# A change to a kernel

A Trainium2 kernel in Tile for eight cores. Each change is traced through the code before it is run; then its result is given, and at the end why.

## The inputs

From the reference program:

~~~python
D_MODEL = 1024
BATCH = 1
SEQ = 1024
DEPTH = 2
CHUNK = 64
N_MIXERS = 2
EPS = 1e-6
GM_BLOCK = 128
GM_HEADS = 8
GM_WIDTH = 2 * D_MODEL
GM_HEAD_DIM = GM_WIDTH // GM_HEADS
HG_EXPAND = 128
HG_HEADS = D_MODEL // HG_EXPAND
HG_KEY = HG_EXPAND
HG_VAL = D_MODEL // HG_HEADS
FFN_HIDDEN = 2816
CONV_WIDTH = 3
N_A = (DEPTH + 1) // 2
N_B = DEPTH // 2
kernel_name = "hybrid_gmlp_hgrn2_convffn_adaln"
_drawn_inputs = setup_float32
def setup_float32(seed: int = 0) -> dict:
    key = jax.random.key(0)
    ks = jax.random.split(key, 20)
    nrm = jax.random.normal
    f32 = jnp.float32
    D, F2 = D_MODEL, 2 * FFN_HIDDEN
    return {
        "x": nrm(ks[0], (BATCH, SEQ, D), f32),
        "c": nrm(ks[1], (BATCH, D), f32),
        "gm_w_in": nrm(ks[2], (N_A, D, 2 * GM_WIDTH), f32) * D ** -0.5,
        "gm_ln_g": 1.0 + 0.02 * nrm(ks[3], (N_A, GM_WIDTH), f32),
        "gm_ln_b": 0.02 * nrm(ks[4], (N_A, GM_WIDTH), f32),
        "gm_w_s": nrm(ks[5], (N_A, GM_HEADS, GM_BLOCK, GM_BLOCK), f32) * GM_BLOCK ** -0.5,
        "gm_b_s": 1.0 + 0.1 * nrm(ks[6], (N_A, GM_HEADS, GM_BLOCK), f32),
        "gm_w_out": nrm(ks[7], (N_A, GM_WIDTH, D), f32) * GM_WIDTH ** -0.5,
        "hg_w_in": nrm(ks[8], (N_B, D, 4 * D), f32) * D ** -0.5,
        "hg_lb": 0.5 * nrm(ks[9], (N_B, D), f32),
        "hg_gn_g": 1.0 + 0.02 * nrm(ks[10], (N_B, D), f32),
        "hg_w_out": nrm(ks[11], (N_B, D, D), f32) * D ** -0.5,
        "ffn_w_up": nrm(ks[12], (DEPTH, D, F2), f32) * D ** -0.5,
        "ffn_conv_w": nrm(ks[13], (DEPTH, CONV_WIDTH, F2), f32) * CONV_WIDTH ** -0.5,
        "ffn_conv_b": 0.02 * nrm(ks[14], (DEPTH, F2), f32),
        "ffn_w_down": nrm(ks[15], (DEPTH, FFN_HIDDEN, D), f32) * FFN_HIDDEN ** -0.5,
        "norm_g": 1.0 + 0.02 * nrm(ks[16], (DEPTH, 2, D), f32),
        "ada_w": nrm(ks[17], (DEPTH, D, 6 * D), f32) * D ** -0.5,
        "ada_b": 0.02 * nrm(ks[18], (DEPTH, 6 * D), f32),
        "final_g": 1.0 + 0.02 * nrm(ks[19], (D,), f32),
    }
def setup_float32(seed=0):
    import zlib
    import numpy as np
    out = dict(_drawn_inputs(seed))
    spreads = {}
    factors = {'gm_ln_g': 17.845,
     'gm_ln_b': 17.808,
     'hg_gn_g': 103.918,
     'ffn_conv_b': 21.807,
     'final_g': 24.319,
     'gm_b_s': 2.735}
    for name, (base, spread) in spreads.items():
        noise = np.random.default_rng([zlib.crc32(name.encode()), seed]).standard_normal(out[name].shape)
        drawn = base * np.exp(spread * noise) if base else spread * noise
        out[name] = __import__('jax').numpy.asarray(drawn.astype(out[name].dtype))
    for name, factor in factors.items():
        out[name] = (out[name] * factor).astype(out[name].dtype)
    return out
def setup_inputs():
    return {k: jnp.asarray(v).astype(jnp.bfloat16) for k, v in setup_float32(0).items()}
~~~

## The kernel

This version passes the check below. Parts that the changes do not touch are left out, as marked.

~~~python
import ml_dtypes
import numpy as np
import concourse.bass as bass
from concourse import mybir
from concourse.libnrt import CoreAddress, logical_to_physical_core_id
from concourse.replica_groups import get_dma_mask_from_physical
AF = mybir.ActivationFunctionType
ALU = mybir.AluOpType
F32 = mybir.dt.float32
BF = mybir.dt.bfloat16
ENG = mybir.EngineType
EPS = 1e-6
P = 128
T = 64
CORES = [list(range(8))]
LEVELS = [64, 32, 16, 8, 4, 2, 1]
LNEXP = "natural_log_exp_and_others"
def input_shard_spec():
    return {}
def _tables():
    t = np.arange(P)
    cum = np.zeros((P, 8, P), np.float32)
# ... lines 23 to 36 left out
    mask.append(np.eye(P, dtype=np.float32))
# ... lines 38 to 41 left out
def kernel(tc, ins, outs):
# ... lines 43 to 48 left out
    V = nc.vector
    G = nc.gpsimd
# ... lines 51 to 57 left out
    ):
        def bank(name):
            return ps.tile([P, 512], F32, name=name, tag="mm", bufs=5)
        def bank_bf(name):
            return ps.tile([P, 1024], BF, name=name, tag="mm", bufs=5)
        def bank_acc(name):
            return ps.tile([P, 512], F32, name=name, tag="acc", bufs=3)
        recent = []
        sync_dep = mybir.DependencyInfo(mybir.DependencyClass.Sync, mybir.DependencyReason.DATA)
        def wload(dst, src, depth=3, after=None):
            i = nc.sync.dma_start(out=dst, in_=src)
            if len(recent) >= depth:
                tc.add_manual_dep(i.ins, recent[-depth].ins.name, sync_dep)
            if after is not None:
                tc.add_manual_dep(i.ins, after.ins.name, sync_dep)
            recent.append(i)
            return i
        row = lambda ap, n: ap.rearrange("(r p) -> r p", p=P)
        tabs = const.tile([P, 1792], BF, name="tabs")
        vecA = const.tile([P, P], BF, name="vecA")
        vecB = const.tile([1, P], BF, name="vecB")
        vec2 = const.tile([48, P], BF, name="vec2")
        V.memset(vecA[:], 0.0)
        vecM = const.tile([12, P], BF, name="vecM")
# ... lines 82 to 88 left out
        def load_ada(name, l, c0, n):
            t = wts.tile([P, 8, n], BF, name=name, tag="ada0a" if n == 256 else "ada")
            src = ins["ada_w"][l].rearrange("(kt p) c -> p kt c", p=P)
            m = 2 if n == 256 else 4
            def pieces(a, b, depth, after=None):
                for h in range(a, b):
                    k = slice(h * 8 // m, (h + 1) * 8 // m)
                    wload(t[:, k, :], src[:, k, bass.ds(pid * n + c0, n)], depth=depth, after=after)
            return t, pieces
# ... lines 98 to 100 left out
        x_tok = const.tile([P, 1024], BF, name="x_tok", tag="two")
# ... lines 102 to 105 left out
        gm_in = wts.tile([P, 8, 2, 256], BF, name="gm_in", tag="win")
        src_gm = ins["gm_w_in"][0].rearrange("(kt p) (s c) -> p kt s c", p=P, s=2)
        def load_gm(s, after=None):
            for z in range(2):
                wload(gm_in[:, z * 4:z * 4 + 4, s, :], src_gm[:, z * 4:z * 4 + 4, s, bass.ds(pid * 256, 256)], depth=9,
                      after=after)
# ... lines 112 to 114 left out
        ws_n = gm.tile([P, P], BF, name="ws_n")
        lng = gm.tile([P, 256], BF, name="lng")
        lnb = gm.tile([P, 256], BF, name="lnb")
        bs1 = gm.tile([1, P], BF, name="bs1")
        V.memset(vec2[:], 0.0)
        def small_loads():
            gd = nc.sync.dma_start
            gd(out=ws_n[:], in_=ins["gm_w_s"][0, bass.ds(pid, 1)].rearrange("o n m -> n (o m)"))
            gd(out=bs1[:], in_=ins["gm_b_s"][0, bass.ds(pid, 1), :])
            gd(out=lng[:], in_=ins["gm_ln_g"][0:1, bass.ds(pid * 256, 256)].to_broadcast([P, 256]))
            gd(out=lnb[:], in_=ins["gm_ln_b"][0:1, bass.ds(pid * 256, 256)].to_broadcast([P, 256]))
        def late_loads():
            gd = nc.sync.dma_start
            gd(out=vecB[0:1, :], in_=ins["hg_gn_g"][0:1, bass.ds(pid * 128, 128)])
            cw = ins["ffn_conv_w"].rearrange("l j (h c) -> (l j h) c", h=2)
            cb = ins["ffn_conv_b"].rearrange("l (h c) -> (l h) c", h=2)
            for t in range(3):
                sz = 128 if t < 2 else 96
                sl = bass.ds(pid * 352 + t * 128, sz)
                gd(out=vec2[t * 16:t * 16 + 12, :sz], in_=cw[:, sl])
                gd(out=vec2[t * 16 + 12:t * 16 + 16, :sz], in_=cb[:, sl])
# ... lines 136 to 138 left out
        def big(name):
            return wts.tile([P, 8, 1024], BF, name=name, tag="w16", bufs=6)
        def load_kt(name, ap, k0, after=None):
            t = big(name)
            src = ap.rearrange("(kt p) c -> p kt c", p=P)
            for k in range(8):
                wload(t[:, k, :], src[:, k0 + k, :], after=after)
            return t
        def load_up(l, after=None):
            t = wts.tile([P, 8, 2, 352], BF, name=f"up{l}", tag="up")
            src = ins["ffn_w_up"][l].rearrange("(kt p) (h c) -> p kt h c", p=P, h=2)
            for h in range(2):
                for z in range(2):
                    wload(t[:, z * 4:z * 4 + 4, h, :], src[:, z * 4:z * 4 + 4, h, bass.ds(pid * 352, 352)], after=after)
            return t
        def load_down(l, i, after=None):
            src = ins["ffn_w_down"][l].rearrange("(r q) c -> q r c", q=352)
            sz = 128 if i < 2 else 96
            t = big(f"down{l}_{i}")
            for h in range(8):
                wload(t[:sz, h, :], src[i * 128:i * 128 + sz, h, :], after=after)
            return t
        ones = const.tile([P, P], BF, name="ones")
        V.memset(ones[:], 1.0)
        inv_d = const.tile([P, P], BF, name="inv_d")
        V.memset(inv_d[:], 1.0 / 1024)
        inv_h = const.tile([P, P], BF, name="inv_h")
        V.memset(inv_h[:], 1.0 / 128)
        epsc = const.tile([P, 1], F32, name="epsc")
        V.memset(epsc[:], EPS)
        zeros = const.tile([P, 512], BF, name="zeros")
        V.memset(zeros[:], 0.0)
        def warm(n):
            p = bank("warm")
            for _ in range(n):
                mm_(p[:], lhsT=ones[:], rhs=zeros[:], start=True, stop=True)
        mhalf = const.tile([P, 4], F32, name="mhalf")
        V.memset(mhalf[:], -0.5)
        nc.scalar.preload_act_table(AF.Silu)
        cT = const.tile([P, P], F32, name="cT")
        pt = bank_bf("pt_c")
        nc.tensor.transpose(pt[:, 0:P], vecA[:], ident)
        cond = const.tile([P, 8], BF, name="cond")
        act(cond[:], pt[:, 40:48], AF.Silu)
        V.tensor_copy(out=cT[:, 0:32], in_=pt[:, 0:32])
        mT = const.tile([P, 12], F32, name="mT")
        nc.scalar.preload_act_table_set(LNEXP)
        xs = []
        for h in range(2):
# ... lines 188 to 191 left out
            xT = actp.tile([P, 8, T], F32, name=f"xT{h}", tag=f"xT{h}", bufs=2)
# ... lines 193 to 199 left out
        V.tensor_copy(out=mT[:], in_=pt[:, 0:12])
# ... lines 201 to 203 left out
        def gains(l, s):
            g = const.tile([P, 8], F32, name=f"gs{l}{s}")
            V.scalar_tensor_tensor(out=g[:], in0=modv[l, 3 * s + 1], scalar=1.0,
                                   in1=cT[:, (l * 2 + s) * 8:(l * 2 + s) * 8 + 8], op0=ALU.add, op1=ALU.mult)
            gsv[l, s] = g
        def modulation(l, w, c0, nt, brow, name):
# ... lines 210 to 214 left out
            mloc = const.tile([P, nt], F32, name=f"ml_{name}")
            V.tensor_tensor(out=mloc[:], in0=pm[:, 0:nt], in1=mT[:, brow:brow + nt], op=ALU.add)
            mall = const.tile([P, 8, nt], F32, name=f"ma_{name}")
# ... lines 218 to 225 left out
        def bc(v, n=8):
            return v.unsqueeze(2).to_broadcast([P, n, T])
        def sumsq_mm(sq, name):
            ss = bank(f"ss_{name}")
            for d in range(8):
                mm_(ss[:, 0:T], lhsT=inv_d[:], rhs=sq[:, d, :], start=(d == 0), stop=(d == 7))
            return ss
        def rstd_act(ss, h, name):
            ln = actp.tile([P, T], F32, name=f"ln_{name}", tag=f"ln{h}")
            act(ln[:], ss[:, 0:T], AF.Ln, bias=epsc[:])
            rstd = actp.tile([P, T], F32, name=f"rstd_{name}", tag=f"rstd{h}")
            act(rstd[:], ln[:], AF.Exp, scale=-0.5)
            return rstd
        def squares(x, h, name):
            sq = actp.tile([P, 8, T], BF, name=f"sq_{name}", tag=f"sq{h}")
            for q in range(4):
                act(sq[:, 2 * q:2 * q + 2, :], x[:, 2 * q:2 * q + 2, :], AF.Square)
            return sq
        def pool_op(f):
            with tc.issue_after(sent[-1].ins):
                f()
        hps = [[actp.tile([P, 2, 8, T], BF, name=f"hp{h}{g}") for g in range(4)] for h in range(2)]
        def hk(h, k):
            return hps[h][k // 2][:, k % 2]
        def send(cc, h, g, hh, sem):
            n = cc.remote_dma_broadcast_einops(hps[h][g][:], hh[:, 2 * g:2 * g + 2, :], remote_sem=sem,
                                               repeat="R p d f -> S p d R f")
            sent.append(cc.last_trigger)
            cc.wait_inc(sem, n, acquire=[hps[h][g][:]])
        def modulated(h, xg, row, gain, shift, name, emit):
            hh = actp.tile([P, 8, T], BF, name=f"h_{name}", tag=f"h{h}")
            def product(g):
                sl = slice(2 * g, 2 * g + 2)
                by = row[:].unsqueeze(1).to_broadcast([P, 2, T]) if row is not None else bc(gain[:, sl], 2)
                V.tensor_tensor(out=xg[:, sl, :], in0=xg[:, sl, :], in1=by, op=ALU.mult)
# ... lines 261 to 267 left out
        def norm_start(h, l, s, name, on=lambda f: f(V)):
            sq = squares(xs[h], h, name)
            xg = actp.tile([P, 8, T], F32, name=f"xg_{name}", tag=f"xg{h}")
            on(lambda e: e.tensor_tensor(out=xg[:], in0=xs[h][:], in1=bc(gsv[l, s][:]), op=ALU.mult))
            return sq, xg
        def norm(h, l, s, name, begun=None):
            sq, xg = begun or norm_start(h, l, s, name)
            rstd = rstd_act(sumsq_mm(sq, name), h, name)
            with tc.collective(replica_groups=CORES, shared_outs=[t[:] for t in hps[h]], sems=4) as cc:
                modulated(h, xg, rstd, None, modv[l, 3 * s], name, lambda g, hh: send(cc, h, g, hh, cc.sems[g]))
        def acc_pair(name):
            return [bank_acc(f"{name}{g}") for g in range(2)]
        def residual(h, acc, l, s, name, dt=F32):
            xn = actp.tile([P, 8, T], dt, name=f"x_{name}", tag=f"xT{h}", bufs=2)
            m = modv[l, 3 * s + 2]
            for d in range(8):
                V.scalar_tensor_tensor(out=xn[:, d, :], in0=acc[d // 4][:, (d % 4) * T:(d % 4 + 1) * T],
                                       scalar=m[:, d:d + 1], in1=xs[h][:, d, :], op0=ALU.mult, op1=ALU.add)
            xs[h] = xn
        def proj(acc, w, r, first, last, sz=P, hook=None, at=0):
            order = [(k, d) for g in range(2) for k in range(8) for d in range(4 * g, 4 * g + 4)]
            if last:
                order = [(k, d) for d in range(8) for k in range(8)]
            for n, (k, d) in enumerate(order):
                if hook and n == at:
                    hook()
                mm_(acc[d // 4][:, (d % 4) * T:(d % 4 + 1) * T], lhsT=w[:sz, k, d * 128:(d + 1) * 128], rhs=r(k),
                    start=(first and n in (0, 32)), stop=(last and k == 7), skip_group_check=True)
# ... lines 296 to 303 left out
        with tc.collective(replica_groups=CORES, shared_outs=[t[:] for h in range(2) for t in hps[h]], sems=8) as cc:
            for h in range(2):
                xg = actp.tile([P, 8, T], F32, name=f"xg_g{h}", tag=f"xg{h}")
# ... lines 307 to 310 left out
                modulated(h, xg, None, gsv[0, 0], modv[0, 0], f"g{h}",
                          lambda g, hh: send(cc, h, g, hh, cc.sems[4 * h + g]))
        small_loads()
        late_loads()
        ada0b_go(2, 4, 3, sent[-1])
        wsT = gm.tile([P, P], BF, name="wsT")
        v2T = const.tile([P, 48], F32, name="v2T")
        def setup_gm():
            pw = bank_bf("pw")
            nc.tensor.transpose(pw[:, 0:P], ws_n[:], ident)
            V.tensor_copy(out=wsT[:], in_=pw[:, 0:P])
            V.memset(wsT[64:128, 0:64], 0.0)
        mixb = gm.tile([P, 256], BF, name="mixb")
        def setup_bias():
            pb = bank("pb")
            for j in range(2):
                mm_(pb[:, j * 128:(j + 1) * 128], lhsT=lnb[:, j * 128:(j + 1) * 128], rhs=wsT[:], start=True, stop=False)
                mm_(pb[:, j * 128:(j + 1) * 128], lhsT=ones[0:1, :], rhs=bs1[:], start=False, stop=True)
            V.tensor_copy(out=mixb[:], in_=pb[:, 0:256])
        def setup_rest():
            pt = bank_bf("pt_vec")
            nc.tensor.transpose(pt[:, 0:1], vecB[:], ident[0:1, 0:1])
            V.tensor_copy(out=cT[:, 40:41], in_=pt[:, 0:1])
            pt2 = bank_bf("pt_vec2")
            nc.tensor.transpose(pt2[:, 0:48], vec2[:], ident[0:48, 0:48])
            V.tensor_copy(out=v2T[:], in_=pt2[:, 0:48])
        vvs = [gm.tile([P, 4, 256], F32, name=f"vv{h}") for h in range(2)]
        uTs = [gm.tile([P, 2, 512], BF, name=f"uT{h}") for h in range(2)]
        stalls = [gm.tile([P, 8, 4, 2], F32, name=f"stall{h}") for h in range(2)]
        rts = [gm.tile([P, 8, P], BF, name=f"rt{h}") for h in range(2)]
        def gm_v(h):
            vv = vvs[h]
            st = gm.tile([P, 4, 2], F32, name=f"st{h}")
            bn = gm.tile([P, 4, 6], F32, name=f"bn{h}")
            pv = [bank(f"pv{h}{z}") for z in range(2)]
            order = [(b, k) for g in range(4) for b in range(4) for k in (2 * g, 2 * g + 1)]
            if h:
                order = [(b, k) for b in range(4) for k in range(8)]
            for b, k in order:
                mm_(pv[b // 2][:, (b % 2) * 256:(b % 2 + 1) * 256], lhsT=hk(h, k)[:, 2 * b:2 * b + 2, :],
                    rhs=gm_in[:, k, 1, :], start=(k + b % 2 == 0), stop=(k == 7), skip_group_check=True)
            for z in range(2):
                act(vv[:, 2 * z:2 * z + 2, :].rearrange("p a b -> p (a b)"), pv[z][:], AF.Gelu)
            for b in range(4):
                V.bn_stats(out=bn[:, b, :], in_=vv[:, b, :])
            for b in range(4):
                V.bn_aggr(out=st[:, b, :], in_=bn[:, b, :])
            with tc.collective(replica_groups=CORES, shared_outs=[stalls[h][:]], sems=1) as cc:
                n = cc.remote_dma_broadcast_einops(stalls[h][:].rearrange("p r b t -> p r (b t)"),
                                                   st[:].rearrange("p b t -> p (b t)"),
                                                   remote_sem=cc.sems[0], repeat="R p f -> S p R f")
                sent.append(cc.last_trigger)
                cc.wait_inc(cc.sems[0], n, acquire=[stalls[h][:]])
        def gm_u(h, j):
            pu = bank(f"pu{h}{j}")
            for k in range(8):
                mm_(pu[:], lhsT=gm_in[:, k, 0, j * 128:(j + 1) * 128], rhs=hk(h, k), start=(k == 0), stop=(k == 7))
            act(uTs[h][:, j, :], pu[:], AF.Gelu)
        mixes = [{}, {}]
        def gm_stats(h):
            S = stalls[h][:].rearrange("p r b t -> p b t r")
            acc = gm.tile([P, 4, 2], F32, name=f"sta{h}")
            V.tensor_reduce(out=acc[:], in_=S, op=ALU.add, axis=mybir.AxisListType.X)
            mu = gm.tile([P, 4], F32, name=f"mu{h}")
            V.tensor_single_scalar(mu[:], acc[:, :, 0], 0.125, op=ALU.mult)
            dv = gm.tile([P, 4, 8], F32, name=f"dv{h}")
            V.tensor_tensor(out=dv[:], in0=S[:, :, 0, :], in1=mu[:].unsqueeze(2).to_broadcast([P, 4, 8]),
                            op=ALU.subtract)
            V.tensor_tensor(out=dv[:], in0=dv[:], in1=dv[:], op=ALU.mult)
            d2 = gm.tile([P, 4], F32, name=f"d2{h}")
            V.tensor_reduce(out=d2[:], in_=dv[:], op=ALU.add, axis=mybir.AxisListType.X)
            V.tensor_tensor(out=d2[:], in0=d2[:], in1=acc[:, :, 1], op=ALU.add)
            V.tensor_scalar(out=d2[:], in0=d2[:], scalar1=0.125, scalar2=EPS, op0=ALU.mult, op1=ALU.add)
            rs = gm.tile([P, 4], F32, name=f"rsv{h}")
            pool_op(lambda: G.tensor_tensor(out=rs[:], in0=d2[:], in1=mhalf[:], op=ALU.pow))
            mixes[h].update(mu=mu, rs=rs)
        def gm_centre(h):
            vn = gm.tile([P, 4, 256], BF, name=f"vn{h}")
            for b in range(4):
                V.scalar_tensor_tensor(out=vn[:, b, :], in0=vvs[h][:, b, :], scalar=mixes[h]["mu"][:, b:b + 1],
                                       in1=lng[:], op0=ALU.subtract, op1=ALU.mult)
            mixes[h]["vn"] = vn
        def gm_weights(h):
            w = gm.tile([P, 4, P], BF, name=f"wsr{h}")
            V.tensor_tensor(out=w[:], in0=wsT[:].unsqueeze(1).to_broadcast([P, 4, P]),
                            in1=mixes[h]["rs"][:].unsqueeze(2).to_broadcast([P, 4, P]), op=ALU.mult)
            mixes[h]["w"] = w
        def gm_mix(h):
            vn, w = mixes[h]["vn"], mixes[h]["w"]
            gT = gm.tile([P, 8, 2, T], BF, name=f"gT{h}")
            for j in range(2):
                pS = bank(f"pS{h}{j}")
                mm_(pS[:], lhsT=ident, rhs=mixb[:, j * 128:(j + 1) * 128].unsqueeze(1).to_broadcast([P, 4, P]),
                    start=True, stop=False, skip_group_check=True)
# ... lines 405 to 407 left out
                V.tensor_tensor(out=gT[:, :, j, :], in0=pS[:].rearrange("p (s t) -> p s t", t=T),
                                in1=uTs[h][:, j, :].rearrange("p (s t) -> p s t", t=T), op=ALU.mult)
            with tc.collective(replica_groups=CORES, shared_outs=[rts[h][:]], sems=1) as cc:
                n = cc.remote_dma_broadcast_einops(rts[h][:], gT[:].rearrange("p s j t -> p s (j t)"),
                                                   remote_sem=cc.sems[0], rearrange="R p S f -> S p R f")
                sent.append(cc.last_trigger)
                cc.wait_inc(cc.sems[0], n, acquire=[rts[h][:]])
        def gm_out(h, part, acc, hook=None, at=0):
            r = rts[h][:].rearrange("p r (j t) -> p (r j) t", j=2)
            proj(acc, w_out[part], lambda k: r[:, part * 8 + k, :], part == 0, part == 1, hook=hook, at=at)
        gm_v(0)
        setup_gm()
# ... lines 420 to 432 left out
        gm_stats(1)
        gm_mix(0)
        gm_centre(1)
        gm_weights(1)
        gm_u(1, 1)
        gm_mix(1)
        setup_rest()
        gains(0, 1)
        acA = acc_pair("acA_gm")
        gm_out(0, 0, acA)
        gm_out(0, 1, acA)
        residual(0, acA, 0, 0, "r0A")
        nc.scalar.preload_act_table_set(LNEXP)
        acB = acc_pair("acB_gm")
        gm_out(1, 0, acB, hook=lambda: norm(0, 0, 1, "f0A"), at=40)
        gm_out(1, 1, acB)
        residual(1, acB, 0, 0, "r0B")
        ada1_go(2, 4, 3, sent[-1])
        begun = norm_start(1, 0, 1, "f0B")
        gm_pool.__exit__(None, None, None)
        early = {}
        def up_mm(l, up, h, i, idle=0):
            sz = 128 if i < 2 else 96
            pz = [bank(f"z{l}{h}{i}{s}") for s in range(2)]
            for _ in range(idle):
                mm_(pz[0][:], lhsT=ones[:], rhs=zeros[:], start=True, stop=True)
            order = [(s, k) for s in range(2) for k in range(8)]
            if i == 0:
                order = [(s, k) for k in range(8) for s in range(2)]
            for s, k in order:
                mm_(pz[s][:sz, :], lhsT=up[:, k, s, i * 128:i * 128 + sz], rhs=hk(h, k), start=(k == 0), stop=(k == 7))
            return pz
        def up_tile(l, up, h, i, s, hook=None, at=3):
            sz = 128 if i < 2 else 96
            p = bank(f"z{l}{h}{i}{s}")
            for k in range(8):
                if hook and k == at:
                    hook()
                mm_(p[:sz, :], lhsT=up[:, k, s, i * 128:i * 128 + sz], rhs=hk(h, k), start=(k == 0), stop=(k == 7))
            return p
        early[0, 0] = up_mm(0, up0, 0, 0)
        halo = const.tile([P, 6, 2], F32, name="halo")
        edge = const.tile([P, 6, 2], F32, name="edge")
        V.memset(halo[:], 0.0)
        v2 = v2T[:].rearrange("p (i c) -> p i c", c=16)
        def edges(l):
            taps = [v2[:, :, l * 6 + 2 * j:l * 6 + 2 * j + 2].unsqueeze(3) for j in range(2)]
            e, f = (t[:].rearrange("p (i s) t -> p i s t", s=2) for t in (edge, halo))
            V.tensor_tensor(out=e, in0=f, in1=taps[0].to_broadcast([P, 3, 2, 2]), op=ALU.mult)
            V.tensor_tensor(out=f[..., 0:1], in0=f[..., 1:2], in1=taps[1], op=ALU.mult)
            V.tensor_tensor(out=e[..., 0:1], in0=e[..., 0:1], in1=f[..., 0:1], op=ALU.add)
        def conv_start(l, h, i, pz, cv):
            sz = 128 if i < 2 else 96
            w = [[v2[:sz, i, l * 6 + 2 * j + s:l * 6 + 2 * j + s + 1] for j in range(3)] for s in range(2)]
            ts = []
            for s, a in enumerate(pz):
                t = cv(f"cv{h}{i}{s}")
                act(t[:sz], a[:sz], AF.Identity, bias=v2[:sz, i, 12 + 2 * l + s:13 + 2 * l + s], scale=w[s][2])
                ts.append(t)
            def tap(n):
                for s, a in enumerate(pz):
                    V.scalar_tensor_tensor(out=ts[s][:sz, n:], in0=a[:sz, :512 - n], scalar=w[s][2 - n],
                                           in1=ts[s][:sz, n:], op0=ALU.mult, op1=ALU.add)
                    if h == 0 and n == 2:
                        V.tensor_copy(out=halo[:sz, i * 2 + s, :], in_=a[:sz, 510:512])
                    if h == 1 and n == 2:
                        V.tensor_tensor(out=ts[s][:sz, 0:2], in0=ts[s][:sz, 0:2], in1=edge[:sz, i * 2 + s, :],
                                        op=ALU.add)
                return ts
            tap(1)
            return lambda: tap(2)
        def conv(l, h, i, pz, cv):
            return conv_start(l, h, i, pz, cv)()
        def ffn(l, up, start_loads, gate, mid, after, join):
            with tc.sbuf_pool(name=f"ffn{l}", bufs=1) as fp:
                rT = [[fp.tile([P, 8, T], BF, name=f"rT{h}{i}") for i in range(3)] for h in range(2)]
                def cv(name):
                    return fp.tile([P, 512], F32, name=name, tag="cv", bufs=4)
                def up_half(h, pre={}):
                    with tc.collective(replica_groups=CORES, shared_outs=[t[:] for t in rT[h]], sems=3) as cc:
                        for i in range(3):
                            sz = 128 if i < 2 else 96
                            tg, tv = pre[i] if i in pre else conv(l, h, i, early.pop((h, i), None) or up_mm(l, up, h, i), cv)
                            ge = fp.tile([P, 512], BF, name=f"ge{h}{i}", tag="ge", bufs=2)
                            act(ge[:sz], tg[:sz], AF.Gelu)
                            g = fp.tile([P, 8, T], BF, name=f"gg{h}{i}", tag="gg", bufs=4)
                            mul = lambda e: e.tensor_tensor(out=g[:sz].rearrange("p a b -> p (a b)"), in0=ge[:sz],
                                                            in1=tv[:sz], op=ALU.mult)
                            if i < 2:
                                pool_op(lambda: mul(G))
                            else:
                                mul(V)
                            n = cc.remote_dma_broadcast_einops(rT[h][i][:sz], g[:sz], remote_sem=cc.sems[i],
                                                               rearrange="R p S f -> S p R f")
                            sent.append(cc.last_trigger)
                            cc.wait_inc(cc.sems[i], n, acquire=[rT[h][i][:]])
                pre = join(cv)
# ... lines 530 to 538 left out
                nc.scalar.preload_act_table_set(LNEXP)
                def down_part(h, i, acc, hook=None, at=0):
                    sz = 128 if i < 2 else 96
                    proj(acc, loads[i], lambda k: rT[h][i][:sz, k, :], i == 0, i == 2, sz, hook, at)
                acA = acc_pair(f"acA_f{l}")
                for i in range(3):
# ... lines 545 to 547 left out
                down_part(1, 0, acB)
                down_part(1, 1, acB, hook=lambda: after(0), at=14)
                down_part(1, 2, acB)
                residual(1, acB, l, 1, f"rf{l}B", BF if l else F32)
                after(1)
        hg_in = wts.tile([P, 8, 4, 128], BF, name="hg_in", tag="win")
        spare = []
        def loads0(go):
            r = [load_down(0, i, after=go) for i in range(3)]
            spare.append(r[1])
            wload(tabs[:, 128:1792], table[:, 128:1792])
            src = ins["hg_w_in"][0].rearrange("(kt p) (s c) -> p kt s c", p=P, s=4)
            for s in (1, 2, 0, 3):
                wload(hg_in[:, :, s, :], src[:, :, s, bass.ds(pid * 128, 128)])
            return r
        def mid0():
            modulation(1, ada1, 0, 6, 6, "1")
        def tok_major(h, s, make=bank):
            p = make(f"pt{h}{s}")
            for g in range(4):
                for b in range(4):
                    for k in (2 * g, 2 * g + 1):
                        mm_(p[:, b * 128:(b + 1) * 128], lhsT=hk(h, k)[:, 2 * b:2 * b + 2, :], rhs=hg_in[:, k, s, :],
                            start=(k + b == 0), stop=(k == 7), skip_group_check=True)
            return p
        abs_ = {}
        def gate_floor(h, pf, pool, tag):
            abs_[h] = pool.tile([P, 512], F32, name=f"ab{h}", tag=tag)
            V.tensor_single_scalar(abs_[h][:], pf[:], -60.0, op=ALU.max)
        def early_f():
            gate_floor(0, tok_major(0, 1), wts, "ada0a")
        def to_hg(h):
            begun = norm_start(h, 1, 0, f"hg{h}")
            if h:
                early_f()
            norm(h, 1, 0, f"hg{h}", begun)
        def to_f0(cv):
            ts = conv(0, 0, 0, early.pop((0, 0)), cv)
            norm(1, 0, 1, "f0B", begun)
            return {0: ts}
        ffn(0, up0, loads0, sent[-3], mid0, to_hg, to_f0)
        with tc.sbuf_pool(name="hg", bufs=1) as hg:
            def flat(ap):
                return ap.rearrange("p a b -> p (a b)")
            def pair(name, shape, dt=BF, bufs=2):
                return [hg.tile(shape, dt, name=f"{name}{h}", tag=name, bufs=bufs) for h in range(2)]
            gsil = pair("gsil", [P, 512])
            lf = pair("lf", [P, 4, P])
            kt = pair("kt", [P, 4, P])
            vt = pair("vt", [P, 4, P])
            kq = [hg.tile([P, 1024], BF, name=f"kq{h}") for h in range(2)]
            kT = [t[:, 0:512] for t in kq]
            qs = [t[:, 512:1024] for t in kq]
            E = [wts.tile([P, 8, 512], BF, name="EA", tag="ada"), hg.tile([P, 8, 512], BF, name="EB")]
            stb = pair("stb", [P, 4, P])
            ro = pair("ro", [P, 8, T])
            st = wts.tile([P, 8, P], F32, name="st", tag="ada0a")
            def feat_major(h, s, make=bank, hook=None, at=3):
                p = make(f"pqg{h}{s}")
                for k in range(8):
                    if hook and k == at:
                        hook()
                    mm_(p[:], lhsT=hg_in[:, k, s, :], rhs=hk(h, k), start=(k == 0), stop=(k == 7))
                return p
            def gates(h):
                ab = abs_[h]
                act(ab[:], ab[:], AF.Exp, scale=-1.0)
                act(flat(lf[h][:]), ab[:], AF.Ln, bias=1.0)
                act(ab[:], flat(lf[h][:]), AF.Exp, scale=-1.0)
            def keys(h):
                V.tensor_scalar(out=flat(kt[h][:]), in0=abs_[h][:], scalar1=-1.0, scalar2=1.0, op0=ALU.mult,
                                op1=ALU.add)
            def floor(p, dst):
                V.tensor_single_scalar(dst, p[:], -60.0, op=ALU.max)
            def sigmoid(h, s, dst):
                e = const.tile([P, 512], F32, name=f"sg{h}{s}", tag="two")
                act(e[:], dst, AF.Exp, scale=-1.0)
                act(e[:], e[:], AF.Ln, bias=1.0)
                r = hg.tile([P, 512], BF, name=f"sgb{h}{s}", tag="sgb", bufs=2)
                act(r[:], e[:], AF.Exp, scale=-1.0)
                return r
            def expo_mm(h, c):
                pe = [bank(f"pe{h}{c}{g}") for g in range(2)]
                for g in range(2):
                    mm_(pe[g][:], lhsT=lf[h][:, c, :], rhs=m_cum[:, g * 4:g * 4 + 4, :], start=True, stop=True)
                def rest():
                    for g in range(2):
                        act(E[h][:, g * 4:g * 4 + 4, c * 128:(c + 1) * 128],
                            pe[g][:].rearrange("p (l t) -> p l t", l=4), AF.Exp, scale=-1.0)
                return rest
            def expo(h, c):
                expo_mm(h, c)()
            dec = [hg.tile([P, 4], F32, name=f"dec{h}") for h in range(2)]
            khat = {}
            def transp(h):
                pk = ps.tile([P, 1024], BF, name=f"pk{h}", tag="mm" if h else "acc", bufs=5 if h else 3)
                for c in range(4):
                    nc.tensor.transpose(pk[:, c * 128:(c + 1) * 128], kt[h][:, c, :], ident)
                V.tensor_copy(out=kT[h], in_=pk[:, 0:512])
            def decays(h):
                psf = bank(f"psf{h}")
                mm_(psf[:], lhsT=m_suf, rhs=lf[h][:], start=True, stop=True)
                ptot = bank(f"ptot{h}")
                for c in range(4):
                    mm_(ptot[:, c:c + 1], lhsT=lf[h][:, c, :], rhs=ones[:, 0:1], start=True, stop=True)
                kh = khat[h] = hg.tile([P, 4, P], BF, name=f"khat{h}", tag="khat")
                act(flat(kh[:]), psf[:], AF.Exp, scale=-1.0)
                act(dec[h][:], ptot[:, 0:4], AF.Exp, scale=-1.0)
                pool_op(lambda: G.tensor_tensor(out=kh[:], in0=kh[:], in1=kt[h][:], op=ALU.mult))
            def states_mm(h):
                pkv = (bank if h else bank_acc)(f"pkv{h}")
                for c in range(4 - h):
                    mm_(pkv[:, c * 128:(c + 1) * 128], lhsT=khat[h][:, c, :], rhs=vt[h][:, c, :],
                        start=True, stop=True)
                return pkv
            def advance(h, c, pkv):
                n = h * 4 + c
                src = pkv[:, c * 128:(c + 1) * 128]
                if n == 0:
                    V.tensor_copy(out=st[:, 1, :], in_=src)
                elif n < 7:
                    V.scalar_tensor_tensor(out=st[:, n + 1, :], in0=st[:, n, :], scalar=dec[h][:, c:c + 1],
                                           in1=src, op0=ALU.mult, op1=ALU.add)
                if c == 2:
                    c0 = 1 - h
                    pool_op(lambda: G.tensor_copy(out=stb[h][:, c0:, :], in_=st[:, h * 4 + c0:h * 4 + 4, :]))
            def halves(ap, b):
                return ap.rearrange("p (n two b) -> p n two b", two=2, b=b)
            def scale(h, z, a=0, b=7):
                ts = slice(z * 256, (z + 1) * 256)
                f = kq[h][:, z * 256:z * 256 + 1]
                for n in range(a, b):
                    w = LEVELS[n]
                    e = E[h][:, n, ts].rearrange("p (n two b) -> p n two b", two=2, b=w)
                    v = bass.AP(f.tensor, f.offset, [f.ap[0], (2 * w, 128 // w), (512 + w, 2), (1, w)])
                    V.tensor_tensor(out=e, in0=e, in1=v, op=ALU.mult)
                if b == 7:
                    pool_op(lambda: G.tensor_tensor(out=E[h][:, 7, ts], in0=E[h][:, 7, ts], in1=qs[h][:, ts], op=ALU.mult))
            def top(h, make, idle=0):
                pl = make(f"pl{h}")
                for _ in range(idle):
                    mm_(pl[:], lhsT=ones[:], rhs=zeros[:], start=True, stop=True)
                for c in range(4):
                    o = c * 128
                    mm_(pl[0:T, c * T:(c + 1) * T], lhsT=E[h][:, 0, o:o + T], rhs=E[h][:, 0, o + T:o + 128],
                        start=True, stop=True)
                w = hg.tile([T, 4, T], BF, name=f"w64{h}", tag="w64")
                act(flat(w[:]), pl[0:T, 0:4 * T], AF.Copy)
                return w
            def scores_mm(h, c, make=bank):
                cs = slice(c * 128, (c + 1) * 128)
                pc = make(f"pc{h}{c}")
                for n, b in enumerate(LEVELS):
                    if n:
                        mm_(pc[:, (n - 1) * T:n * T], lhsT=E[h][:, n, cs], rhs=halves(E[h][:, n, cs], b)[:, :, 1, :],
                            start=True, stop=True)
                mm_(pc[:, 384:512], lhsT=kT[h][:, cs], rhs=qs[h][:, cs], start=True, stop=True)
                return pc
            def scores(h, c, pc):
                W = hg.tile([P, 512], BF, name=f"W{h}{c}", tag="W", bufs=4)
                V.tensor_tensor(out=W[:], in0=pc[:], in1=m_msk, op=ALU.mult)
                return W
            def outs_mm(h, c, W, w64, po):
                o = po[:, c * 128:(c + 1) * 128]
                mm_(o, lhsT=vt[h][:, c, :], rhs=W[:, 384:512], start=(c == 0), stop=False, skip_group_check=True)
                mm_(o[:, T:], lhsT=vt[h][0:T, c, :], rhs=w64[:, c, :], start=False, stop=False, skip_group_check=True)
                for n, b in enumerate(LEVELS):
                    if n:
                        mm_(halves(o, b)[:, :, 1, :], lhsT=vt[h][:, c, :], rhs=W[:, (n - 1) * T:n * T],
                            start=False, stop=(n == 6 and h + c == 0), skip_group_check=True)
            def carry_mm(h, po):
                for c in range(1 - h, 4):
                    mm_(po[:, c * 128:(c + 1) * 128], lhsT=stb[h][:, c, :], rhs=E[h][:, 7, c * 128:(c + 1) * 128],
                        start=False, stop=True, skip_group_check=True)
            def gnorm(h, po):
                sq = hg.tile([P, 512], BF, name=f"sqo{h}", tag="khat")
                act(sq[:], po[:], AF.Square)
                def rest():
                    pss = bank(f"pss{h}")
                    mm_(pss[:], lhsT=inv_h[:], rhs=sq[:], start=True, stop=True)
                    og = hg.tile([P, 8, T], BF, name=f"og{h}", tag="kt", bufs=2)
                    V.scalar_tensor_tensor(out=flat(og[:]), in0=po[:], scalar=cT[:, 40:41], in1=gsil[h][:],
                                           op0=ALU.mult, op1=ALU.mult)
                    rs = hg.tile([P, 512], F32, name=f"rs{h}", tag="rs")
                    act(rs[:], pss[:], AF.Ln, bias=epsc[:])
                    act(rs[:], rs[:], AF.Exp, scale=-0.5)
                    V.tensor_tensor(out=flat(og[:]), in0=flat(og[:]), in1=rs[:], op=ALU.mult)
                    with tc.collective(replica_groups=CORES, shared_outs=[ro[h][:]], sems=1) as cc:
                        n = cc.remote_dma_broadcast_einops(ro[h][:], og[:], remote_sem=cc.sems[0],
                                                           rearrange="R p S f -> S p R f")
                        sent.append(cc.last_trigger)
                        cc.wait_inc(cc.sems[0], n, acquire=[ro[h][:]])
                return rest
            go = sent[-5]
            hg_out = load_kt("hg_out", ins["hg_w_out"][0], 0, after=go)
            up1 = load_up(1)
            down1 = [big(f"down1_{i}") for i in range(3)]
            def load_down1(a, b, after=None):
                src = ins["ffn_w_down"][1].rearrange("(r q) c -> q r c", q=352)
                for n in range(a, b):
                    i, h = divmod(n, 8)
                    sz = 128 if i < 2 else 96
                    wload(down1[i][:sz, h, :], src[i * 128:i * 128 + sz, h, :], after=after)
            load_down1(0, 4)
            def silu(dst, r, e):
                e.tensor_tensor(out=dst, in0=dst, in1=r[:], op=ALU.mult)
            def values(h):
                p = tok_major(h, 2, bank_acc)
                def rest():
                    V.tensor_copy(out=flat(vt[h][:]), in_=p[:])
                return rest
            gates(0)
            floor(feat_major(0, 0), qs[0])
            keys(0)
            expo(0, 0)
            r = sigmoid(0, 0, qs[0])
            silu(qs[0], r, V)
            expo(0, 1)
            vc = values(0)
            transp(0)
            vc()
            scale(0, 0)
            floor(feat_major(0, 3), gsil[0][:])
            expo(0, 2)
            expo(0, 3)
            decays(0)
            r0 = sigmoid(0, 3, gsil[0][:])
            pool_op(lambda: silu(gsil[0][:], r0, G))
            scale(0, 1)
            gate_floor(1, tok_major(1, 1), hg, "rs")
            w64 = top(0, bank_acc)
            gates(1)
            pcs = [scores_mm(0, c) for c in range(2)]
            pkv = states_mm(0)
            pcs += [scores_mm(0, c) for c in range(2, 4)]
            Ws = []
            for c in range(4):
                Ws.append(scores(0, c, pcs[c]))
                advance(0, c, pkv)
            po = bank_acc("po0")
            for c in range(2):
                outs_mm(0, c, Ws[c], w64, po)
            expo(1, 0)
            for c in range(2, 4):
                outs_mm(0, c, Ws[c], w64, po)
            ex = expo_mm(1, 1)
            carry_mm(0, po)
            keys(1)
            fin = gnorm(0, po)
            ex()
            pq = feat_major(1, 0, bank, fin)
            transp(1)
            floor(pq, qs[1])
            expo(1, 2)
            expo(1, 3)
            r = sigmoid(1, 0, qs[1])
            silu(qs[1], r, V)
            decays(1)
            scale(1, 0)
            load_down1(4, 11, sent[-1])
            acA = acc_pair("acA_hg")
            proj(acA, hg_out, lambda k: ro[0][:, k, :], True, True)
            residual(0, acA, 1, 0, "rhA")
            begun = norm_start(0, 1, 1, "f1A")
            scale(1, 1, 0, 3)
            pg = feat_major(1, 3, bank_acc, lambda: norm(0, 1, 1, "f1A", begun), 5)
            load_down1(11, 19, sent[-1])
            pcs = [scores_mm(1, c) for c in range(2)]
            vc = values(1)
            scale(1, 1, 3)
            w64 = top(1, bank)
            Ws = [scores(1, c, pcs[c]) for c in range(2)]
            vc()
            floor(pg, gsil[1][:])
            Ws += [scores(1, c, scores_mm(1, c, bank_acc)) for c in range(2, 4)]
            r1 = sigmoid(1, 3, gsil[1][:])
            pool_op(lambda: silu(gsil[1][:], r1, G))
            z = up_mm(1, up1, 0, 0)
            pkv = states_mm(1)
            for c in range(3):
                advance(1, c, pkv)
            cvs = wts.tile([P, 4, 512], F32, name="cvs", tag="ada")
            tap = conv_start(1, 0, 0, z, lambda n: cvs[:, int(n[-1]), :])
            po = bank_acc("po1")
            for c in range(4):
                outs_mm(1, c, Ws[c], w64, po)
            carry_mm(1, po)
            fin = gnorm(1, po)
            z = [up_tile(1, up1, 0, 1, 0, fin)]
            load_down1(19, 24, sent[-1])
            pre = {0: tap()}
            z.append(up_tile(1, up1, 0, 1, 1))
            tap = conv_start(1, 0, 1, z, lambda n: cvs[:, 2 + int(n[-1]), :])
            acB = acc_pair("acB_hg")
            proj(acB, hg_out, lambda k: ro[1][:, k, :], True, True)
        def to_f1(cv):
            residual(1, acB, 1, 0, "rhB")
            begun = norm_start(1, 1, 1, "f1B")
            early[0, 2] = [up_tile(1, up1, 0, 2, 0, lambda: norm(1, 1, 1, "f1B", begun), 5)]
            early[0, 2].append(up_tile(1, up1, 0, 2, 1))
            pre[1] = tap()
            return pre
        fin_pool = tc.sbuf_pool(name="fin", bufs=1)
        fin = fin_pool.__enter__()
        grow = fin.tile([T, 1024], BF, name="grow")
        nc.sync.dma_start(out=grow[:], in_=ins["final_g"][:].unsqueeze(0).to_broadcast([T, 1024]))
        def final_start(h, pt):
            x = xs[h]
            sq = squares(x, h, f"fin{h}")
            pss = bank(f"ss_fin{h}")
            for d in range(8):
                nc.tensor.transpose(pt[0:T, d * 128:(d + 1) * 128], x[:, d, :], ident)
            for d in range(8):
                mm_(pss[0:T, 0:1], lhsT=sq[:, d, :], rhs=inv_d[:, 0:1], start=(d == 0), stop=(d == 7))
            rstd = fin.tile([T, 2], F32, name=f"rstd_fin{h}")
            act(rstd[:, 0:1], pss[0:T, 0:1], AF.Ln, bias=epsc[0:T])
            act(rstd[:, 1:2], rstd[:, 0:1], AF.Exp, scale=-0.5)
            return rstd
        to_root = []
        def final_send(h, pt, rstd):
            y = fin.tile([T, 1024], BF, name=f"y{h}")
            yall = (hg_out, spare[0])[h][0:T]
            dst = out[0, h * 512:(h + 1) * 512, :].rearrange("(r p) d -> p r d", p=T)
            sl = [slice(g * 256, (g + 1) * 256) for g in range(4)]
            if h == 0:
                to_root.append(tc.collective(replica_groups=CORES, shared_outs=[hg_out[:], spare[0][:]], sems=8))
                to_root.append(to_root[0].__enter__())
            cc = to_root[1]
            for g in range(4):
                V.scalar_tensor_tensor(out=y[:, sl[g]], in0=pt[0:T, sl[g]], scalar=rstd[:, 1:2], in1=grow[:, sl[g]],
                                       op0=ALU.mult, op1=ALU.mult)
            for arm in tc.SwitchCoreId([ENG.Pool]):
                rank = arm.logical % 8
# ... lines 881 to 889 left out
            for g in range(4):
                nc.sync.dma_start(out=dst[:, :, sl[g]], in_=yall[:, :, sl[g]])
        def final(h):
            pt = bank_bf(f"py{h}")
            final_send(h, pt, final_start(h, pt))
        ffn(1, up1, lambda go: down1, None, lambda: None, final, to_f1)
        to_root[0].__exit__(None, None, None)
        fin_pool.__exit__(None, None, None)
~~~

## The check

Each version is built for the chip and then run in the instruction-level simulator with its race detector on. The run must end, and the outputs must be finite and agree with the reference within bounds. A version can fail by a data race, a semaphore race, a deadlock, NaN or inf, wrong values, a read of memory that it has not written, or a refusal by the build. The simulator fills memory that was never written with NaN and refuses most reads of bytes that still belong to an earlier tile. Tile gives a tile its slot at its first write; tiles of one tag take their slots in the order in which the code first writes them, while other ready work may be reordered; a deadlock over slots is found when the kernel is built.

## Change 1, to the kernel above

~~~diff
--- before.py
+++ after.py
@@ -451,7 +451,7 @@
         begun = norm_start(1, 0, 1, "f0B")
         gm_pool.__exit__(None, None, None)
         early = {}
-        def up_mm(l, up, h, i, idle=0):
+        def up_mm(l, up, h, i, idle=0, hook=None):
             sz = 128 if i < 2 else 96
             pz = [bank(f"z{l}{h}{i}{s}") for s in range(2)]
             for _ in range(idle):
@@ -459,7 +459,9 @@
             order = [(s, k) for s in range(2) for k in range(8)]
             if i == 0:
                 order = [(s, k) for k in range(8) for s in range(2)]
-            for s, k in order:
+            for n, (s, k) in enumerate(order):
+                if hook and n == 8:
+                    hook()
                 mm_(pz[s][:sz, :], lhsT=up[:, k, s, i * 128:i * 128 + sz], rhs=hk(h, k), start=(k == 0), stop=(k == 7))
             return pz
         def up_tile(l, up, h, i, s, hook=None, at=3):
@@ -619,19 +621,20 @@
                                 op1=ALU.add)
             def floor(p, dst):
                 V.tensor_single_scalar(dst, p[:], -60.0, op=ALU.max)
-            def sigmoid(h, s, dst):
+            def sigmoid_start(h, s, dst):
                 e = const.tile([P, 512], F32, name=f"sg{h}{s}", tag="two")
                 act(e[:], dst, AF.Exp, scale=-1.0)
-                act(e[:], e[:], AF.Ln, bias=1.0)
-                r = hg.tile([P, 512], BF, name=f"sgb{h}{s}", tag="sgb", bufs=2)
-                act(r[:], e[:], AF.Exp, scale=-1.0)
-                return r
+                return e
+            def silu(dst, e, eng, name):
+                r = hg.tile([P, 512], BF, name=f"sgb{name}", tag="sgb", bufs=2)
+                eng.tensor_scalar(out=r[:], in0=e[:], scalar1=1.0, scalar2=-1.0, op0=ALU.add, op1=ALU.pow)
+                eng.tensor_tensor(out=dst, in0=dst, in1=r[:], op=ALU.mult)
             def expo_mm(h, c):
                 pe = [bank(f"pe{h}{c}{g}") for g in range(2)]
                 for g in range(2):
                     mm_(pe[g][:], lhsT=lf[h][:, c, :], rhs=m_cum[:, g * 4:g * 4 + 4, :], start=True, stop=True)
-                def rest():
-                    for g in range(2):
+                def rest(gs=range(2)):
+                    for g in gs:
                         act(E[h][:, g * 4:g * 4 + 4, c * 128:(c + 1) * 128],
                             pe[g][:].rearrange("p (l t) -> p l t", l=4), AF.Exp, scale=-1.0)
                 return rest
@@ -749,8 +752,6 @@
                     sz = 128 if i < 2 else 96
                     wload(down1[i][:sz, h, :], src[i * 128:i * 128 + sz, h, :], after=after)
             load_down1(0, 4)
-            def silu(dst, r, e):
-                e.tensor_tensor(out=dst, in0=dst, in1=r[:], op=ALU.mult)
             def values(h):
                 p = tok_major(h, 2, bank_acc)
                 def rest():
@@ -760,8 +761,7 @@
             floor(feat_major(0, 0), qs[0])
             keys(0)
             expo(0, 0)
-            r = sigmoid(0, 0, qs[0])
-            silu(qs[0], r, V)
+            silu(qs[0], sigmoid_start(0, 0, qs[0]), V, "q0")
             expo(0, 1)
             vc = values(0)
             transp(0)
@@ -771,9 +771,9 @@
             expo(0, 2)
             expo(0, 3)
             decays(0)
-            r0 = sigmoid(0, 3, gsil[0][:])
-            pool_op(lambda: silu(gsil[0][:], r0, G))
+            e0 = sigmoid_start(0, 3, gsil[0][:])
             scale(0, 1)
+            pool_op(lambda: silu(gsil[0][:], e0, G, "g0"))
             gate_floor(1, tok_major(1, 1), hg, "rs")
             w64 = top(0, bank_acc)
             gates(1)
@@ -794,35 +794,41 @@
             carry_mm(0, po)
             keys(1)
             fin = gnorm(0, po)
-            ex()
+            ex([0])
             pq = feat_major(1, 0, bank, fin)
+            ex([1])
             transp(1)
             floor(pq, qs[1])
             expo(1, 2)
+            e1 = sigmoid_start(1, 0, qs[1])
             expo(1, 3)
-            r = sigmoid(1, 0, qs[1])
-            silu(qs[1], r, V)
-            decays(1)
-            scale(1, 0)
+            silu(qs[1], e1, V, "q1")
             load_down1(4, 11, sent[-1])
             acA = acc_pair("acA_hg")
             proj(acA, hg_out, lambda k: ro[0][:, k, :], True, True)
+            scale(1, 0, 0, 3)
             residual(0, acA, 1, 0, "rhA")
             begun = norm_start(0, 1, 1, "f1A")
-            scale(1, 1, 0, 3)
-            pg = feat_major(1, 3, bank_acc, lambda: norm(0, 1, 1, "f1A", begun), 5)
+            scale(1, 0, 3, 6)
+            pg = feat_major(1, 3, bank_acc, lambda: norm(0, 1, 1, "f1A", begun), 7)
             load_down1(11, 19, sent[-1])
+            scale(1, 0, 6)
+            vc = values(1)
+            scale(1, 1)
+            decays(1)
             pcs = [scores_mm(1, c) for c in range(2)]
-            vc = values(1)
-            scale(1, 1, 3)
-            w64 = top(1, bank)
             Ws = [scores(1, c, pcs[c]) for c in range(2)]
             vc()
+            w64 = []
+            def late_scores():
+                w64.append(top(1, bank))
+                pcs = [scores_mm(1, 2, bank_acc), scores_mm(1, 3)]
+                Ws.extend(scores(1, 2 + c, pcs[c]) for c in range(2))
+            z = up_mm(1, up1, 0, 0, 0, late_scores)
+            w64 = w64[0]
             floor(pg, gsil[1][:])
-            Ws += [scores(1, c, scores_mm(1, c, bank_acc)) for c in range(2, 4)]
-            r1 = sigmoid(1, 3, gsil[1][:])
-            pool_op(lambda: silu(gsil[1][:], r1, G))
-            z = up_mm(1, up1, 0, 0)
+            e1g = sigmoid_start(1, 3, gsil[1][:])
+            pool_op(lambda: silu(gsil[1][:], e1g, G, "g1"))
             pkv = states_mm(1)
             for c in range(3):
                 advance(1, c, pkv)
~~~

### Trace

Step 1. The diff, hunk by hunk.
- `up_mm` gains `hook`, called at `n == 8`. It touches tag "mm" (`z…` banks) and whatever the hook allocates.
- `sigmoid` becomes `sigmoid_start` (Exp into `e`, tag "two") plus `silu` (`r`, tag "sgb", then the product). `rest` takes `gs`.
- The old `silu` goes.
- h=0: the two gate calls are rewritten, and `e0`'s product moves after `scale(0, 1)`.
- h=1: `ex` is split. `scale(1, 0)` is split 0–3, 3–6, 6–7, and `scale(1, 1)` is whole. `decays(1)` and `values(1)` move. The norm hook goes from k=5 to k=7. `top` and the last two scores move inside `up_mm` as `late_scores`. `floor(pg)` and the gate follow it.

Step 2. Arithmetic of the new sigmoid. `eng.tensor_scalar(... scalar1=1.0, scalar2=-1.0, op0=ALU.add, op1=ALU.pow)` gives (e+1)^-1 with e = exp(-x). Can it overflow? `floor` applies `-60.0, op=ALU.max` to every `dst` first, so e is at most about 1.1e26, finite in fp32, and the inverse is about 9e-27, which bf16 can hold. The old chain computed exp(-ln(1+e)), the same function. `dst` keeps x until the product, because `sigmoid_start` writes only `e`. Values agree.

Step 3. Operand legality. `e` is F32 SBUF, `r` is bf16 SBUF, and `dst` is bf16 SBUF (`qs`, `gsil`). On Pool no operand is PSUM, so the bar on GpSimd reaching PSUM is not met. Both scalars are immediates. The printed code already runs `ALU.pow` on Pool in `gm_stats`, though as `tensor_tensor`. The Trainium skill does not say whether `pow` is allowed as a second scalar op on either engine; this stays a small residual doubt. The two inputs of each product start at partition 0, so the different-quadrant hang does not arise.

Step 4. Could the second Pool instruction read a stale `r`? The Trainium skill (GPSIMD Engine Reference) warns that consecutive Pool instructions do not order different cores. Here writer and reader cover the same partitions, so each core reads its own 16; besides, `r` is a tile whose RAW dependency Tile tracks. On Vector the same tracked dependency supplies the semaphore that same-engine read-after-write needs.

Step 5. Tags "two" and "sgb". `e` now lives until `silu` reads it. Order of first writes: sg00, sg03, sg10, sg13. Readers: q0 before sg03, g0 (Pool) before sg10, q1 before sg13. Even one slot suffices: each reader is earlier in the code than the next write and depends only on earlier work. "sgb" has 2 slots, written q0, g0, q1, g1, each consumed by the next instruction of its own `silu`. The size of `e` is 2048 bytes, the same as before. No growth.

Step 6. "mm" (5 slots) around the `ex` split. `expo_mm(1, 1)` fills pe110 and pe111. `ex([0])` frees pe110. `pq10` is written at k=0, and at k=3 `fin` writes `pss0`. Live: pe111, pq10, pss0, three in all, or four if pe110 is late. `ex([1])` frees pe111, then pk1, pe120/pe121 and pe130/pe131 come one pair at a time. E[1] block c=1 gets levels 0–3 from g=0 and 4–7 from g=1, so all 8 are written before `scale(1, 0, 0, 3)`. No slot shortage.

Step 7. The split of `scale(1, 0)`. Loops n=0,1,2, then 3,4,5, then 6: all seven levels once. `if b == 7` fires only in the last piece, so level 7 is multiplied by `qs[1]` once. Inputs: kT[1] from `transp(1)` and qs[1] after `silu(qs[1], e1, V, "q1")`, both earlier. `scale(1, 1)` has defaults 0 to 7. Scores 0 and 1 read columns 0–255 after the z=0 pieces; scores 2, 3 and `top` read after z=1 as well. Complete.

Step 8. Could the moved Pool multiply wait for itself? `issue_after(sent[-1].ins)` now names the last f1A trigger for level 7, z=0, and for the khat product. That trigger needs `rstd`, `xg` and `hh` of h=0, none of which reads E[1] or khat[1]. No cycle. `modulated` is partly left out; its printed lines agree with this.

Step 9. "acc" (3 slots). acA0 and acA1 are released by `residual`. Then pg13 is written; at k=7 the hook writes `ss_f1A` in "mm", which `rstd_act` reads. Next pt12: live pg13, pt12. `vc()` frees pt12 before `up_mm`. Inside the hook pc12: live pg13, pc12. `floor(pg…)` and `scores` free both before po1. At most two are needed outside the pair. Closed by `vc()` standing ahead of `z = up_mm(`.

Step 10. "mm" through the hook. psf1, ptot1 are read in `decays`; pc10, pc11 are read by the two `scores`. In `up_mm` with i=0, n=0 writes z1000, n=1 writes z1001, n=7 is (k=3, s=1). At n=8: pl1, read by Copy, then pc13. Live at worst z1000, z1001, pl1, pc13: four. Matmuls n=8 to 15 continue with `start` false on their own two banks; the hook's starts land in other banks, so no `has_written` bits of z are cleared. Then pkv1 makes three. A legal order exists at every allocation.

Step 11. Other tiles. "khat": khat0, sqo0, khat1, sqo1; sqo0's reader `pss` is in the k=3 hook, before `decays(1)`, and khat1's reader `states_mm(1)` precedes `gnorm(1)`. "kt": kt[1] is last read in `decays(1)`, before og1. "W" has 4 slots: W10–W13 after W00–W03 are consumed by `outs_mm(0…)`. `w64`: the closure appends to the list, and the name is rebound only after `up_mm` returns; `Ws` gets four entries in order 0,1,2,3.

Step 12. f1A overwrites hps[0], whose old readers (h=0 projections) come before; `feat_major(1, 3…)`, around the hook, reads hps[1] only. `values(1)` reads hps[1] before f1B. `up_mm` reads hps[0] after `wait_inc(..., acquire=[hps[h][g][:]])`. The count and order of `sent` are unchanged, so the `sent[-1]` loads name the same triggers. Semaphores are untouched.

Step 13. No fault follows from the traced lines. The riskiest new accesses are the banks opened mid-`up_mm`, closed by the counts in steps 9 and 10, and the longer-lived `e` in "two", closed by each `silu` preceding the next `sigmoid_start`. Left over is the `pow` scalar operation on Vector and Pool. The forecast is that the version passes.

Verdict before the run: it passes the check (chance of passing: 86 in 100).

### Result

The version was refused by the build.

~~~text
AssertionError: tensor_scalar on nc.gpsimd: op0=add and op1=pow must each be one of bypass, add, subtract, mult, max, min, is_equal, is_gt, is_ge, is_le, is_lt, the Pool engine's TENSOR_SCALAR op set (neuron-cc: NCC_IXCG966 "Instruction engine check failed (Pool)"; a bit-vector op pair is a Vector-engine-only form there, NCC_IBIR766). not_equal and the bit-vector ops run on nc.vector.tensor_scalar; divide, pow, mod and abs_max on neither engine's tensor_scalar
~~~

## Trying a fix

Steps 2, 3 and 13 named the line: the `pow` in `silu`'s `tensor_scalar`. The message settles it: `op0=add and op1=pow` is refused on nc.gpsimd, reached by `e0` and `e1g`, and pow runs on neither engine's tensor_scalar, so the two Vector calls need the cure too. A repair can form 1/(1+e) without pow or another ScalarE pass.

~~~diff
--- before.py
+++ after.py
@@ -627,7 +627,7 @@
                 return e
             def silu(dst, e, eng, name):
-                r = hg.tile([P, 512], BF, name=f"sgb{name}", tag="sgb", bufs=2)
-                eng.tensor_scalar(out=r[:], in0=e[:], scalar1=1.0, scalar2=-1.0, op0=ALU.add, op1=ALU.pow)
-                eng.tensor_tensor(out=dst, in0=dst, in1=r[:], op=ALU.mult)
+                V.tensor_single_scalar(e[:], e[:], 1.0, op=ALU.add)
+                V.reciprocal(out=e[:], in_=e[:])
+                eng.tensor_tensor(out=dst, in0=dst, in1=e[:], op=ALU.mult)
             def expo_mm(h, c):
                 pe = [bank(f"pe{h}{c}{g}") for g in range(2)]
~~~

An add and Vector's reciprocal give the sigmoid in fp32, in place in `e`; the floor keeps `e` finite. The product keeps its engine, and bf16 times F32 into bf16 already runs on Pool in `mul(G)` and on Vector in `gnorm`. Tag "sgb" goes, so no space is added. Each product stands before the next write of tag "two", so one slot suffices. The risk left is a second fault in the moved calls, which the build refusal may have hidden. Chance of passing: 84 in 100.

The patched version passed the check.

The run confirms that an add, `V.reciprocal` and a separate product pass the build and the check; the patched version was not run on a chip. The patch cures the fault. It gives up part of the change: the inverses of "g0" and "g1" move from Pool to Vector, and only their products stay on Pool. The shared `silu` mends "q0" and "q1" too, though no run tested their `pow` on Vector alone.

## Why change 1 failed

The rule that decides the case comes from the build's message: legality goes by instruction, engine and op together, and on Pool each op of a `tensor_scalar` is tested on its own. Before the change the old `sigmoid` formed the inverse with `AF.Ln` and `AF.Exp` on ScalarE, and the old `silu` held nothing but a `tensor_tensor` product, so no sigmoid line asked for the refused op.

On a chip. The build refuses this version, so no program exists and nothing reaches a chip.

The trace in hindsight. Step 3 went wrong. It reached the right instruction and leaned on "The printed code already runs `ALU.pow` on Pool in `gm_stats`, though as `tensor_tensor`". It then filed the scalar form as "a small residual doubt". That precedent is a different instruction.

The printed code held a warning. `gm_stats` already uses a `tensor_scalar` with `op0=ALU.mult, op1=ALU.add` on Vector. It then hands the power to a separate `G.tensor_tensor(out=rs[:], in0=d2[:], in1=mhalf[:], op=ALU.pow)`, with `mhalf` memset to -0.5 to supply the exponent as a tensor. No printed `tensor_scalar` in the passing kernel carries `pow`. These are signs, not the rule.

Step 13 then ranked the PSUM banks and the longer-lived `e` as the riskiest new accesses, treated the unsupported op as a remainder, and so made the false forecast that the version passes. The arithmetic of step 2 holds, and the patched version still computes that function, but it says nothing about legality. The patched version keeps the moved calls that steps 9 and 10 count, and it passed with them.

To carry over. When a change adds a `tensor_scalar` on Vector or Pool, or moves one to the other engine, check each of `op0` and `op1` against that instruction's own op set on that engine. A `tensor_tensor` that uses the same op, as `gm_stats` does with `pow`, is no evidence for the scalar form.
